# A change to a kernel

A Trainium2 kernel in Tile for eight cores. Each change is traced through the code before it is run; then its result is given, and at the end why.

## The inputs

From the reference program:

~~~python
D_MODEL = 2048
BATCH = 1
SEQ = 256
DEPTH = 1
N_META = 16
LEAD = 128
N_PAD = LEAD - N_META
MIX_WIDTH = D_MODEL
ATTN_HEADS = 8
ATTN_QK_DIM = 64
ATTN_V_DIM = 2 * ATTN_QK_DIM
ATTN_WIDTH = ATTN_HEADS * ATTN_V_DIM
DN_HEADS = 8
DN_DK = 128
DN_DV = 128
DN_WIDTH = DN_HEADS * DN_DV
CONV_K = 4
CHUNK = 64
Q_BLOCK = 128
FFN_HIDDEN = -(-8 * D_MODEL // (3 * 256)) * 256
EPS = 1e-6
NEG = -1e30
A_Q = ATTN_HEADS * 2 * ATTN_QK_DIM
A_K = ATTN_HEADS * 2 * ATTN_QK_DIM
A_V = ATTN_WIDTH
D_Q = DN_HEADS * DN_DK
D_K = DN_HEADS * DN_DK
D_V = DN_WIDTH
D_Z = DN_WIDTH
D_B = DN_HEADS
D_A = DN_HEADS
COL_SIZES = (A_Q, A_K, A_V, D_Q, D_K, D_V, D_Z, D_B, D_A)
SPLITS = tuple(int(s) for s in np.cumsum(COL_SIZES)[:-1])
IN_COLS = int(sum(COL_SIZES))
CONV_CH = D_Q + D_K + D_V
kernel_name = "hymba_diffattn_gdn_alibi_meta"
_drawn_inputs = setup_float32
def setup_float32(seed: int = 0) -> dict:
    key = jax.random.key(0)
    ks = jax.random.split(key, 20)
    f32 = jnp.float32
    def normal(k, shape, scale):
        return jax.random.normal(k, shape, f32) * scale
    def gain(k, shape):
        return 1.0 + 0.02 * jax.random.normal(k, shape, f32)
    dt = jnp.exp(jax.random.uniform(ks[13], (DEPTH, DN_HEADS), f32,
                                    math.log(1e-3), math.log(1e-1)))
    return {
        "x": normal(ks[0], (BATCH, SEQ, D_MODEL), 1.0),
        "meta_tokens": normal(ks[1], (N_META, D_MODEL), 1.0),
        "attn_norm_w": gain(ks[2], (DEPTH, D_MODEL)),
        "w_in": normal(ks[3], (DEPTH, D_MODEL, IN_COLS), D_MODEL ** -0.5),
        "q_norm_w": gain(ks[4], (DEPTH, ATTN_QK_DIM)),
        "k_norm_w": gain(ks[5], (DEPTH, ATTN_QK_DIM)),
        "lambda_q1": normal(ks[6], (DEPTH, ATTN_QK_DIM), 0.1),
        "lambda_k1": normal(ks[7], (DEPTH, ATTN_QK_DIM), 0.1),
        "lambda_q2": normal(ks[8], (DEPTH, ATTN_QK_DIM), 0.1),
        "lambda_k2": normal(ks[9], (DEPTH, ATTN_QK_DIM), 0.1),
        "subln_w": gain(ks[10], (DEPTH, ATTN_V_DIM)),
        "conv_w": normal(ks[11], (DEPTH, CONV_CH, CONV_K), CONV_K ** -0.5),
        "a_log": jnp.log(jax.random.uniform(ks[12], (DEPTH, DN_HEADS), f32, 1.0, 16.0)),
        "dt_bias": dt + jnp.log(-jnp.expm1(-dt)),
        "o_norm_w": gain(ks[14], (DEPTH, DN_DV)),
        "w_out": normal(ks[15], (DEPTH, MIX_WIDTH, D_MODEL), MIX_WIDTH ** -0.5),
        "ffn_norm_w": gain(ks[16], (DEPTH, D_MODEL)),
        "w_gate": normal(ks[17], (DEPTH, D_MODEL, FFN_HIDDEN), D_MODEL ** -0.5),
        "w_up": normal(ks[18], (DEPTH, D_MODEL, FFN_HIDDEN), D_MODEL ** -0.5),
        "w_down": normal(ks[19], (DEPTH, FFN_HIDDEN, D_MODEL), FFN_HIDDEN ** -0.5),
    }
def setup_float32(seed=0):
    import zlib
    import numpy as np
    out = dict(_drawn_inputs(seed))
    spreads = {}
    factors = {'q_norm_w': 6.302,
     'k_norm_w': 5.383,
     'lambda_q1': 4.22,
     'lambda_k2': 8.0,
     'subln_w': 4.808,
     'o_norm_w': 7.491,
     'ffn_norm_w': 4.589}
    for name, (base, spread) in spreads.items():
        noise = np.random.default_rng([zlib.crc32(name.encode()), seed]).standard_normal(out[name].shape)
        drawn = base * np.exp(spread * noise) if base else spread * noise
        out[name] = __import__('jax').numpy.asarray(drawn.astype(out[name].dtype))
    for name, factor in factors.items():
        out[name] = (out[name] * factor).astype(out[name].dtype)
    return out
def setup_inputs():
    return {k: jnp.asarray(v).astype(jnp.bfloat16) for k, v in setup_float32(0).items()}
~~~

## The kernel

This version passes the check below. Parts that the changes do not touch are left out, as marked.

~~~python
from contextlib import ExitStack
import numpy as np
import concourse.bass as bass
from concourse import mybir
F = mybir.ActivationFunctionType
OP = mybir.AluOpType
AX = mybir.AxisListType
BF = mybir.dt.bfloat16
F32 = mybir.dt.float32
F32R = mybir.dt.float32r
ALL = ("core_a", "core_b", "hbm")
NM = 16
NT = 272
KT = 16
HC = 704
NLV = 7
def input_shard_spec():
    col = (None, None, ALL)
    return {"w_out": col, "w_gate": col, "w_up": col, "w_down": col}
def _tables():
    import ml_dtypes
    i = np.arange(128)
    ident = np.eye(128)
    tg = (i[:, None] > i[None, :]).astype(np.float32)
    lev = []
    for s in range(1, NLV + 1):
# ... lines 27 to 29 left out
        lev.append((same & lo & hi).astype(np.float64))
    cb = np.concatenate([ident, tg] + lev, axis=1).astype(ml_dtypes.bfloat16)
    tok = np.arange(NT)
    bias = np.zeros((8, 128, 144 + 272))
# ... lines 34 to 46 left out
def kernel(tc, ins, outs):
    nc = tc.nc
    V, S, G, T, SP = nc.vector, nc.scalar, nc.gpsimd, nc.tensor, nc.sync
# ... lines 50 to 55 left out
    with ExitStack() as top:
# ... lines 57 to 59 left out
        NB = {"pj": 3, "s": 5}
        es = ExitStack()
        eb = es.enter_context(tc.sbuf_pool(name="eb", bufs=1))
        def st(shape, dt, name):
            return sb.tile(shape, dt, name=name)
        def ps(tag, dt=F32):
            return pp.tile([128, 512 if dt == F32 else 1024], dt, name="ps_" + tag + "L" + str(__import__("sys")._getframe(1).f_lineno), tag=tag, bufs=NB[tag])
        def drive(ready, chains):
            free, made = {}, dict(ready)
            hop = {"P": 0.2, "V": 0.14, "A": 0.14, "G": 0.14, "": 0.0}
            banks = [0.0] * NB["s"]
            def pull(g, late, t, last):
                try:
                    y = next(g)
                except StopIteration:
                    return None
                y = (y, "", "") if isinstance(y, str) else y + ("",) * (3 - len(y))
                o = y[0].rstrip("+-")
                io = y[0][len(o) :]
                return [g, late, t, last, o[0], float(o[1:]), io.count("+"), io.count("-"), y[1].split(), y[2].split()]
            live = [s for s in (pull(g, d, 0.0, "") for g, d in chains) if s]
            while live:
                best = None
                for j, (_, late, t, last, e, _, take, _, need, _) in enumerate(live):
                    if take > len(banks) or any(n not in made for n in need):
                        continue
                    t = max([t] + [made[n] for n in need]) + (hop[last] if last != e else 0.06)
                    t = max(t, free.get(e, 0.0))
                    if take:
                        t = max(t, sorted(banks)[take - 1] + 0.1)
                    if best is None or t + late < best[0] - 1e-9:
                        best = (t + late, j, t)
                assert best is not None, [s[8] for s in live]
                _, j, t = best
                g, late, _, _, e, d, take, give, _, sets = live[j]
                t += d
                banks = sorted(banks)[take:] + [t] * give
                free[e] = t
                for n in sets:
                    made[n] = t + (0.14 if e == "P" else 0.08)
                n = pull(g, late, t, e)
                if n is None:
                    live.pop(j)
                else:
                    live[j] = n
            return made
        S.preload_act_table_set("natural_log_exp_and_others")
        xT = eb.tile([128, KT, NT], BF, name="xT")
        S.dma_start_transpose(out=xT[:, :, 16:144], in_=ins["x"][0, 0:128, :])
        S.dma_start_transpose(out=xT[:, :, 144:272], in_=ins["x"][0, 128:256, :])
        pid = SP.partition_id()
        vt1 = st([16, 128], BF, "vt1")
        G.dma_start(out=vt1[:], in_=ins["attn_norm_w"][0].rearrange("(k p) -> k p", p=128))
        cb = st([128, 2 * 128], BF, "cb")
        G.dma_start(out=cb[:], in_=cb_d[:, 0:256])
        ident, tg = cb[:, 0:128], cb[:, 128:256]
        meta = eb.tile([16, 2048], BF, name="meta")
        G.dma_start(out=meta[:], in_=ins["meta_tokens"][:, :])
        w3 = ins["w_in"][0].rearrange("(k p) f -> p k f", p=128)
        def load_w(col, name, nq=2):
            t = eb.tile([128, KT, 128], BF, name=name)
            n = KT // nq
            for q in range(nq):
                SP.dma_start(
                    out=t[:, n * q : n * q + n, :], in_=w3[:, n * q : n * q + n, bass.ds(pid * 128 + col, 128)]
                )
            return t
        cw = st([128, 3, 4], BF, "cw")
        SP.dma_start(
            out=cw[:], in_=ins["conv_w"][0].rearrange("(c p) j -> p c j", c=3)[bass.ds(pid * 128, 128), :, :]
        )
        sel = st([16, 2], F32, "sel")
        SP.dma_start(out=sel[:], in_=sel_d[bass.ds(pid * 16, 16), :])
        vt2 = st([8, 128], BF, "vt2")
        SP.dma_start(
            out=vt2[0:2, :], in_=ins["ffn_norm_w"][0, bass.ds(pid * 256, 256)].rearrange("(k p) -> k p", p=128)
        )
        dtr = st([1, 2], BF, "dtr")
        V.memset(dtr[:], 0.0)
        SP.dma_start(out=dtr[:, 1:2], in_=ins["dt_bias"][0:1, bass.ds(pid, 1)])
        alog = st([128, 1], BF, "alog")
        SP.dma_start(out=alog[:], in_=ins["a_log"][0:1, bass.ds(pid, 1)].to_broadcast([128, 1]))
        for r, nm in ((2, "q_norm_w"), (3, "k_norm_w")):
            SP.dma_start(
                out=vt2[r : r + 1, :].rearrange("p (a f) -> p a f", a=2),
                in_=ins[nm][0:1, None, :].to_broadcast([1, 2, 64]),
# ... lines 146 to 151 left out
        wba = eb.tile([128, KT, 128], BF, name="wba")
        V.memset(wba[:, :, 16:128], 0.0)
        SP.dma_start(out=wba[:, :, 0:16], in_=w3[:, :, 7168:7184])
        PJ = ["dk", "dq", "dv", "k", "q", "z", "v"]
        COL = {"q": 0, "k": 1024, "v": 2048, "dq": 3072, "dk": 4096, "dv": 5120, "z": 6144}
        W = {}
        lev = eb.tile([128, NLV, 128], BF, name="lev")
        bias = st([128, 416], BF, "bias")
        par = st([128, 2], F32, "par")
        for i, nm in enumerate(PJ):
            W[nm] = load_w(COL[nm], "w_" + nm)
            if i == 2:
                SP.dma_start(out=lev[:], in_=cb_d[:, 256:].rearrange("p (s f) -> p s f", s=NLV))
            if i == 4:
                SP.dma_start(out=bias[:], in_=bias_d[bass.ds(pid * 128, 128), :])
        SP.dma_start(out=par[:], in_=par_d[bass.ds(pid, 1), :].to_broadcast([128, 2]))
        ones = st([128, 128], BF, "ones")
        V.memset(ones[:], 1.0)
# ... lines 170 to 186 left out
        for nm in ("dk", "dv", "dq"):
            xin[nm] = st([128, 3 + NT], BF, "xin_" + nm)
            V.memset(xin[nm][:, 0:3], 0.0)
        def warm(n):
            p = ps("s")
            for _ in range(n):
                T.matmul(p[:, 0:128], ones[:], ones[:], start=True, stop=True)
        warm(46)
        p = ps("s", BF)
        T.transpose(p[:, 0:16], vt1[:], ident[0:16, 0:16])
        vc1 = st([128, 16], F32, "vc1")
        V.tensor_copy(vc1[:], p[:, 0:16])
        p = ps("s", BF)
        for k in range(KT):
            T.transpose(p[:, 16 * k : 16 * k + 16], meta[:, 128 * k : 128 * k + 128], ident[0:16, 0:16])
        V.tensor_copy(xT[:, :, 0:16], p[:, 0:256].rearrange("p (k t) -> p k t", k=KT))
        xres = st([128, 2, 256], BF, "xres")
        SP.dma_start(out=xres[:], in_=xT[:, bass.ds(pid * 2, 2), 16:272])
        wo = st([128, KT, 256], BF, "wo")
        SP.dma_start(out=wo[:], in_=ins["w_out"][0].rearrange("(k p) f -> p k f", p=128))
        wg, wu = [], []
        g3 = ins["w_gate"][0].rearrange("(k p) f -> p k f", p=128)
        u3 = ins["w_up"][0].rearrange("(k p) f -> p k f", p=128)
        CH = ((0, 384), (384, 320))
        def load_gu(tg_, tu_, ch, qs_):
            c0, n = CH[ch]
            if len(wg) == ch:
                wg.append(tg_)
                wu.append(tu_)
            for q in qs_:
                SP.dma_start(out=wg[ch][:, 8 * q : 8 * q + 8, :], in_=g3[:, 8 * q : 8 * q + 8, c0 : c0 + n])
                SP.dma_start(out=wu[ch][:, 8 * q : 8 * q + 8, :], in_=u3[:, 8 * q : 8 * q + 8, c0 : c0 + n])
        GU0 = [st([128, KT, CH[0][1]], BF, f"w{c}0") for c in "gu"]
        load_gu(*GU0, 0, (0, 1))
        xw = eb.tile([128, KT, NT], BF, name="xw")
        TB = ((0, 16), (16, 128), (144, 128))
        dg = eb.tile([128, 3, 4, 128], BF, name="dg")
# ... lines 224 to 228 left out
        ident_f = st([128, 128], F32, "ident_f")
        G.tensor_copy(ident_f[:], ident)
        G.memset(leo[:, 128:256], 1.0)
        G.memset(leo0[:, 16:NT], 1.0)
        G.tensor_scalar(le, tg, -1.0, 1.0, op0=OP.mult, op1=OP.add)
        G.tensor_copy(leo0[:, 0:16], leo[0:16, 0:16])
        for c in (1, 2, 0):
            for j in range(4):
                G.tensor_scalar(dg[:, c, j, :], ident, cwf[:, c, j : j + 1], 1.0, op0=OP.mult, op1=OP.mult)
        def rsq(dst, src, scale, bias_ap, lbias=None):
            S.activation(dst, src, F.Ln, bias=bias_ap, scale=scale)
            if lbias is None:
                S.activation(dst, dst, F.Exp, scale=-0.5)
            else:
                S.activation(dst, dst, F.Exp, scale=-0.5, bias=lbias)
        rstd = st([128, NT], F32, "rstd")
        def norm_x():
            for g in range(8):
                yield "V0.4", "x", f"xw{g}"
                for j in range(2 * g, 2 * g + 2):
                    V.tensor_scalar(xw[:, j, :], xT[:, j, :], vc1[:, j : j + 1], None, op0=OP.mult)
        sumsq_t = {}
        epr = st([1, NT], F32R, "epr")
        def sumsq():
            sqs = sumsq_t
            for g in range(3):
                yield "A1.0", "x" + " add0" * (g == 2), f"sq{g}"
                sqs[g] = eb.tile([128, 4, NT], BF, name=f"sq{g % 2}")
                S.activation(sqs[g][:], xT[:, 4 * g : 4 * g + 4, :], F.Square)
        def sumsq3():
            yield "V0.6", "x xw7", "sq3"
            sumsq_t[3] = eb.tile([128, 4, NT], BF, name="sq3")
            V.tensor_tensor(sumsq_t[3][:], xT[:, 12:16, :], xT[:, 12:16, :], op=OP.mult)
        def sums():
            for g in range(2):
                yield "V0.6", ("sq0 sq1 xw3", "sq2 sq3")[g], f"add{g}"
                s0, s1 = sumsq_t[2 * g], sumsq_t[2 * g + 1]
                V.tensor_tensor(s1[:], s0[:], s1[:], op=OP.add)
                for j in range(4):
                    yield "P0.14" if g + j else "P0.14+"
                    if g + j == 0:
                        pss = ps("s")
# ... lines 271 to 282 left out
        PW = {nm: (W[nm], 16 if nm in "qz" else 0) for nm in PJ}
        pjt = {}
        def proj_ba():
            for k in range(KT):
                yield "P0.14" if k else "P0.14+", f"w_ba xw{k // 2}"
                if k == 0:
                    p = ps("s")
# ... lines 290 to 295 left out
            for c, (t0, n) in enumerate(TB):
                T.matmul(p[0:n, 2 * c : 2 * c + 2], baT[:, t0 : t0 + n], sel[:], start=True, stop=False)
                T.matmul(p[0:n, 2 * c : 2 * c + 2], ones[0:1, 0:n], dtr[:], start=False, stop=True)
            yield "V0.2-", "", "p_ba"
            V.tensor_copy(vb[0:16, 0, :], p[0:16, 0:2])
            V.tensor_copy(vb[:, 1:3, :], p[:, 2:6].rearrange("p (c f) -> p c f", c=2))
        def projections():
            for i, nm in enumerate(PJ):
                wait = f"p_{PJ[i - 3]}" if i >= 3 else ""
                w, lo = PW[nm]
                for k in range(KT):
                    yield "P0.14", f"w_{nm}{k // 8} xw{k // 2} {wait}", "pp_" + nm if k == KT - 1 else ""
                    if k == 0:
                        pjt[nm] = ps("pj")
                    T.matmul(pjt[nm][:, 0 : NT - lo], w[:, k, :], xw[:, k, lo:], start=(k == 0), stop=(k == KT - 1))
        def evict(nm, dst):
            yield "V0.36", f"rstd pp_{nm}", "p_" + nm
            V.tensor_tensor(dst, pjt[nm][:, 0 : NT - PW[nm][1]], rstd[:, PW[nm][1] :], op=OP.mult)
        def silu(e, m):
            yield "A0.32"
            S.activation(e, m, F.Exp, scale=-1.0)
            yield "A0.32"
            S.activation(e, e, F.Ln, bias=1.0)
            yield "A0.32"
            S.activation(e, e, F.Exp, scale=-1.0)
        def dn_conv(o, c, lo, name):
# ... lines 322 to 324 left out
            for j in range(4):
                yield "P0.14" if j else "P0.14+"
                if j == 0:
                    y = ps("s")
# ... lines 329 to 332 left out
            e = eb.tile([128, n], F32, name="e_" + name)
            yield from silu(e[:], m[:])
            if name == "dv":
                yield "G0.85"
                G.tensor_tensor(o[:], m[:], e[:], op=OP.mult)
            else:
                yield "V0.35"
                V.tensor_tensor(o[:], m[:], e[:], op=OP.mult)
        def l2n(o, s_, n, lbias, sets, name):
            q = st([128, n], BF, "sq_" + name)
            if name == "dq":
                yield "A0.28"
                S.activation(q[:], s_[:], F.Square)
            else:
                yield "V0.2"
                V.tensor_tensor(q[:], s_[:], s_[:], op=OP.mult)
# ... lines 349 to 352 left out
            r = eb.tile([128, n], F32, name="r_l2")
            S.activation(r[:], z[:, 0:n], F.Ln, bias=eps[:])
            yield "A0.32"
            if lbias is None:
                S.activation(r[:], r[:], F.Exp, scale=-0.5)
            else:
                S.activation(r[:], r[:], F.Exp, scale=-0.5, bias=lbias)
            yield "V0.35", "", sets
# ... lines 361 to 370 left out
        def dn_k():
            yield from dn_conv(ks, 1, 0, "dk")
            yield from l2n(kn, ks, NT, None, "kn", "dk")
        def decays():
# ... lines 375 to 385 left out
            yield "V0.45"
            V.scalar_tensor_tensor(gt[:], vb[:, :, 1], 0.0, nab[:], op0=OP.max, op1=OP.add)
            ghl = st([128, 3, 2], BF, "ghl")
            V.tensor_scalar(ghl[:, :, 0], gt[:], ea[:], None, op0=OP.mult)
            V.scalar_tensor_tensor(ghl[:, :, 1], gt[:], ea[:], ghl[:, :, 0], op0=OP.mult, op1=OP.subtract)
            yield "P1.4++"
            gr, gc = ps("s"), ps("s")
            T.matmul(gc[0:16, 0:2], le[0:16, 0:16], ghl[0:16, 0, :], start=True, stop=True)
            T.matmul(gc[:, 2:4], ones[0:16, :], ghl[0:16, 0, :], start=True, stop=False)
            T.matmul(gc[:, 2:4], le, ghl[:, 1, :], start=False, stop=True)
            T.matmul(gc[:, 4:6], ones[0:16, :], ghl[0:16, 0, :], start=True, stop=False)
            T.matmul(gc[:, 4:6], ones[:], ghl[:, 1, :], start=False, stop=False)
            T.matmul(gc[:, 4:6], le, ghl[:, 2, :], start=False, stop=True)
            for e in range(2):
                T.matmul(
                    gr[:, 0:NT], ghl[0:16, 0, e : e + 1].to_broadcast([16, 128]), leo0[:], start=(e == 0), stop=False
                )
                T.matmul(
                    gr[:, 16:NT], ghl[:, 1, e : e + 1].to_broadcast([128, 128]), leo[:], start=False, stop=False
                )
                T.matmul(
                    gr[:, 144:NT], ghl[:, 2, e : e + 1].to_broadcast([128, 128]), le, start=False, stop=(e == 1)
                )
            yield "A0.3"
# ... lines 410 to 413 left out
            ncol = st([128, 3], F32, "ncol")
            V.tensor_reduce(ncol[0:16, 0:1], gc[0:16, 0:2], axis=AX.X, op=OP.add, negate=True)
            V.tensor_reduce(
                ncol[:, 1:3], gc[:, 2:6].rearrange("p (b e) -> p b e", b=2), axis=AX.X, op=OP.add, negate=True
            )
            yield "V0.07", "", "beta"
            V.tensor_scalar(nbeta[:], beta[:], -1.0, None, op0=OP.mult)
            for d, n, c, lo, w in ((dec1, 128, 1, 16, "A0.35"), (dec2, 128, 2, 144, "A0.2"), (dec0, 16, 0, 0, "A0.35-")):
                yield w
                S.activation(d[:], gr[0:n, lo:NT], F.Relu, bias=ncol[0:n, c : c + 1])
                yield "A0.31" if c != 2 else "A0.2", "", f"dec{c}"
                S.activation(d[:], d[:], F.Exp, scale=-1.0)
            yield "G0.35"
# ... lines 427 to 433 left out
        us = [eb.tile([128, NLV, 128], BF, name=f"u{c}") for c in (1, 2)]
# ... lines 435 to 461 left out
        def inverse(u, n, levels, c):
            f = n / 128
            yield "V0.14", f"u{c}"
            x = wk.tile([n, 2, n], BF, name=f"inv{c}")
            V.tensor_tensor(x[:, 1, :], u[:, 0, :], ident[0:n, 0:n], op=OP.add)
            yield "P0.07+"
            q = ps("s", BF)
            T.transpose(q[0:n, 0:n], x[:, 1, :], ident[0:n, 0:n])
            yield "V0.13-"
            V.tensor_copy(x[:, 0, :], q[0:n, 0:n])
            for s in range(2, levels + 1):
                yield "P0.08+", f"v{c}" if s > 2 and c else ""
                q = ps("s")
                T.matmul(q[0:n, 0:n], u[:, s - 1, :], x[:, 0, :], start=True, stop=True)
                yield f"A{0.06 + 0.1 * f}-"
                y = wk.tile([n, n], BF, name=f"invy{c}")
                S.copy(y[:], q[0:n, 0:n])
                last = s == levels
                yield "P0.15+"
# ... lines 481 to 483 left out
                T.matmul(q[0:n, n : 2 * n], y[:], x[:, 1, :], start=True, stop=True)
                yield f"V{0.08 + 0.26 * f}-", "", f"t{c}" if last else ""
                x_ = x
                x = wk.tile([n, 2, n], BF, name=f"inv{c}")
                lo = n if last else 0
                V.tensor_tensor(
                    x[:].rearrange("p a b -> p (a b)")[:, lo:],
                    q[0:n, lo : 2 * n],
                    x_[:].rearrange("p a b -> p (a b)")[:, lo:],
                    op=OP.add,
                )
            xts[c] = x[:, 1, :]
# ... lines 496 to 524 left out
        def dn_v():
            yield from dn_conv(vs, 2, 0, "dv")
            yield "P0.4+"
            p = ps("s", BF)
            for c, (t0, n) in enumerate(TB):
                T.transpose(p[0:n, 128 * c : 128 * c + 128], vs[:, t0 : t0 + n], ident)
            yield "V0.33-", "", "v12"
            V.tensor_copy(v0[:], p[0:16, 0:128])
            V.tensor_copy(v12[:].rearrange("p a b -> p (a b)"), p[:, 128:384])
        wq8 = st([128, 1], F32, "wq8")
        nlam = st([128, 1], F32, "nlam")
        sub8 = st([128, 1], F32, "sub8")
        vc = st([128, 8], F32, "vc")
        ka = st([128, NT], F32R, "ka")
        qa = st([128, 256], F32R, "qa")
        osend = [st([128, 256], BF, f"osend{a}") for a in range(2)]
        def att_consts():
            yield "P0.05+", "vt2"
            p = ps("s", BF)
            T.transpose(p[:, 0:8], vt2[:], ident[0:8, 0:8])
            yield "V0.75-"
            V.tensor_copy(vc[:], p[:, 0:8])
            V.tensor_scalar(wq8[:], vc[:, 2:3], 0.125, None, op0=OP.mult)
            lam = st([128, 1], F32, "lam")
            V.tensor_tensor(lam[:], vc[:, 6:7], vc[:, 7:8], op=OP.mult)
            lam2 = st([128, 2], F32, "lam2")
            V.tensor_scalar(lam2[:], mlo[:], lam[:], None, op0=OP.mult)
            V.tensor_scalar(sub8[:], vc[:, 4:5], 0.8, None, op0=OP.mult)
            yield "P0.05+"
            p = ps("s")
            T.matmul(p[:, 0:2], ones_f[:], lam2[:], start=True, stop=True)
            yield "A0.06-"
            S.activation(lam2[:], p[:, 0:2], F.Exp)
            yield "V0.27", "", "vc"
            V.tensor_tensor(nlam[:], lam2[:, 1:2], lam2[:, 0:1], op=OP.subtract)
            V.tensor_scalar(nlam[:], nlam[:], -0.2, None, op0=OP.add)
        def qk_norm(n, name):
            raw = lambda: pjt[name][:, 0:n]
            yield "A0.37", "pp_" + name
            q = st([128, n], BF, "sqn_" + name)
            S.activation(q[:], raw(), F.Square)
            yield "P0.3+", "epr"
            z = ps("s")
            T.matmul(z[:, 0:n], blk[:], q[:], start=True, stop=False)
            T.matmul(z[:, 0:n], ones_f[0:1, :].bitcast(F32R), epr[:, NT - n :], start=False, stop=True)
            yield "A0.37-"
            rr = eb.tile([128, n], F32, name="rr_" + name)
            S.activation(rr[:], z[:, 0:n], F.Ln, scale=1.0 / 64)
            yield "A0.32"
            S.activation(rr[:], rr[:], F.Exp, scale=-0.5)
            yield "V0.41", "vc", "p_" + name
            dst, w = (ka, vc[:, 3:4]) if name == "k" else (qa, wq8[:])
            V.scalar_tensor_tensor(dst[:], raw(), w, rr[:], op0=OP.mult, op1=OP.mult)
        pts = {}
        prs = {}
        asum = [st([128, 2], F32, f"asum{h}") for h in range(2)]
        def scores(h, m):
            nk = 144 + 128 * h
            yield f"P{nk * 0.001}+", "bias p_q p_k"
            s_ = ps("s")
            T.matmul(s_[:, 0:nk], ident, bias[:, 144 * h : 144 * h + nk], start=True, stop=False)
            T.matmul(
                s_[:, 0:nk],
                qa[64 * m : 64 * m + 64, 128 * h : 128 * h + 128],
                ka[64 * m : 64 * m + 64, 0:nk],
                start=False,
                stop=True,
            )
            yield f"V{0.07 + nk / 1000}"
            mx = st([128, 1], F32, f"mx{h}{m}")
            V.tensor_reduce(mx[:], s_[:, 0:nk], axis=AX.X, op=OP.max, negate=True)
            yield f"A{0.2 + nk / 1000}-", "", f"e{h}{m}"
            e = st([128, nk], F32, f"pexp{h}{m}")
            S.activation(e[:], s_[:, 0:nk], F.Exp, bias=mx[:], accum_out=asum[h][:, m : m + 1])
            prs[h, m] = e
        def softmax(h):
            nk = 144 + 128 * h
            sm = asum[h]
            yield "V0.35", f"e{h}0 e{h}1 vc"
            pr = [prs[h, 0], prs[h, 1]]
            V.reciprocal(sm[:], sm[:])
# ... lines 606 to 609 left out
            pm = st([128, nk], BF, f"pm{h}")
            V.scalar_tensor_tensor(pm[:], pr[0][:], sm[:, 0:1], pr[1][:], op0=OP.mult, op1=OP.add)
            yield f"P{0.3 + 0.1 * h}+"
            q = ps("s", BF)
            T.transpose(q[0:16, 0:128], pm[:, 0:16], ident)
            for c in range(h + 1):
                T.transpose(q[:, 128 + 128 * c : 256 + 128 * c], pm[:, 16 + 128 * c : 144 + 128 * c], ident)
            yield "A0.16"
            pt0 = st([16, 128], BF, f"pt0{h}")
            S.copy(pt0[:], q[0:16, 0:128])
            yield f"V{0.13 + 0.07 * h}-"
            pt = st([128, 128 + 128 * h], BF, f"pt{h}")
            V.tensor_copy(pt[:], q[:, 128 : 256 + 128 * h])
            yield f"P{0.14 + 0.07 * h}+", "va"
            po = ps("s")
            T.matmul(po[:, 0:128], va[0:16, 0, :], pt0[:], start=True, stop=False)
            for c in range(h + 1):
                T.matmul(po[:, 0:128], va[:, 1 + c, :], pt[:, 128 * c : 128 * c + 128], start=False, stop=(c == h))
            yield "A0.16"
            q = st([128, 128], BF, f"sq_oa{h}")
            S.activation(q[:], po[:, 0:128], F.Square)
            yield "P0.07"
            T.matmul(po[:, 256:384], ones[:], q[:], start=True, stop=True)
            yield "A0.25"
            rr = st([128, 128], F32, f"rr_oa{h}")
            S.activation(rr[:], po[:, 256:384], F.Ln, bias=eps[:], scale=1.0 / 128)
            yield "A0.2"
            S.activation(rr[:], rr[:], F.Exp, scale=-0.5)
            yield "V0.26-"
            V.scalar_tensor_tensor(osend[0][:, 128 * h : 128 * h + 128], po[:, 0:128], sub8[:], rr[:], op0=OP.mult, op1=OP.mult)
            yield "V0.0", "", f"oa{h}"
        def att_v():
            yield from evict("v", vT[:])
            yield "P0.4+"
            p = ps("s", BF)
            for c, (t0, n) in enumerate(TB):
                T.transpose(p[0:n, 128 * c : 128 * c + 128], vT[:, t0 : t0 + n], ident)
            yield "A0.4-", "", "va"
            S.copy(va[0:16, 0, :], p[0:16, 0:128])
            S.copy(va[:, 1:3, :].rearrange("p a b -> p (a b)"), p[:, 128:384])
        gz = st([128, 256], F32, "gz")
        def z_gate():
            yield from evict("z", zr[:])
            yield "V0.2", "vc"
            V.tensor_scalar(zr[:], zr[:], -40.0, None, op0=OP.max)
            e = eb.tile([128, 256], F32, name="e_dk")
            yield from silu(e[:], zr[:])
            yield "V0.4", "", "gz"
            V.scalar_tensor_tensor(gz[:], zr[:], vc[:, 5:6], e[:], op0=OP.mult, op1=OP.mult)
        ys = {}
        tt = [st([128, 128], F32, f"t_od{h}") for h in range(2)]
        def dn_out():
            yield "P0.05+", "t0 v12"
            q = ps("s")
            T.matmul(q[0:16, 0:128], xts[0], v0[:], start=True, stop=True)
            yield "A0.17-"
            y0 = st([16, 128], BF, "y0")
            S.copy(y0[:], q[0:16, 0:128])
            ys[0] = y0
            for h in range(2):
                yield "P0.2+"
                q = ps("s")
                T.matmul(q[:, 0:128], w0[:, 16 + 128 * h : 144 + 128 * h], ys[0][:], start=True, stop=(h == 0))
                if h == 1:
                    T.matmul(q[:, 0:128], w1[:, 128:256], ys[1][:], start=False, stop=True)
                yield "V0.2-"
                r_ = st([128, 128], BF, f"rhs{h}")
                V.tensor_tensor(r_[:], q[:, 0:128], v12[:, h, :], op=OP.add)
                yield "P0.07+", f"t{h + 1}"
                q = ps("s")
                T.matmul(q[:, 0:128], xts[1 + h], r_[:], start=True, stop=True)
                yield "A0.16-", "", f"y{h + 1}"
                y = st([128, 128], BF, f"y{h + 1}")
                S.copy(y[:], q[:, 0:128])
                ys[1 + h] = y
        def dn_o(h):
            yield "P0.2+", f"aa{h} y{h + 1}"
            po = ps("s")
            T.matmul(po[:, 0:128], ys[0][:], a0[:, 128 * h : 128 * h + 128], start=True, stop=False)
            T.matmul(po[:, 0:128], ys[1][:], a1[:, 128 * h : 128 * h + 128], start=False, stop=(h == 0))
            if h == 1:
                T.matmul(po[:, 0:128], ys[2][:], a2[:], start=False, stop=True)
            yield "A0.16"
            q = st([128, 128], BF, f"sq_od{h}")
            S.activation(q[:], po[:, 0:128], F.Square)
            yield "P0.07"
            T.matmul(po[:, 256:384], ones[:], q[:], start=True, stop=True)
            yield "A0.25"
            rr = st([128, 128], F32, f"rr_od{h}")
            S.activation(rr[:], po[:, 256:384], F.Ln, bias=eps[:], scale=1.0 / 128)
            yield "A0.2"
            S.activation(rr[:], rr[:], F.Exp, scale=-0.5)
            yield "V0.2-"
            V.tensor_tensor(tt[h][:], po[:, 0:128], rr[:], op=OP.mult)
            yield "V0.2", "gz"
            V.tensor_tensor(osend[1][:, 128 * h : 128 * h + 128], tt[h][:], gz[:, 128 * h : 128 * h + 128], op=OP.mult)
            yield "V0.0", "", f"od{h}"
        ready = dict(x=15.2, w_ba=16.4, sel=15.5, vt2=23.5, bias=32.0)
        LD, t = [], 16.3
        for i in range(len(PJ)):
            t += 2.92 + (i == 3) * 0.67 + (i == 5) * 0.45
            LD.append(t)
        for nm, t in zip(PJ, LD):
            ready[f"w_{nm}0"] = t - 1.46
            ready[f"w_{nm}1"] = t
        PE, ACT, DVE = mybir.EngineType.PE, mybir.EngineType.Activation, mybir.EngineType.DVE
        with tc.manual_schedule(engines={PE, ACT, DVE}):
            warm(30)
            chains = [
                (norm_x(), 0.1),
                (sumsq(), 0),
                (sumsq3(), 0),
                (sums(), 0),
                (proj_ba(), 0.05),
                (decays(), 0.05),
                (dn_k(), 0),
                (lower(), 0),
                (inverse(us[0], 128, 7, 1), 0.05),
                (inverse(us[1], 128, 7, 2), 0.05),
                (inverse(u0, 16, 4, 0), 0.05),
                (dn_out(), 0),
                (qk_norm(NT, "k"), 0),
                (qk_norm(256, "q"), 0.05),
                (dn_q(), 0),
                (dn_v(), 0.05),
                (dn_o(0), 0.05),
                (dn_o(1), 0.1),
                (projections(), 0),
                (scores(0, 0), 0),
                (scores(0, 1), 0),
                (scores(1, 0), 0.05),
                (scores(1, 1), 0.05),
                (att_consts(), 0.05),
                (att_v(), 0.05),
                (softmax(0), 0.1),
                (softmax(1), 0.05),
                (z_gate(), 0.05),
            ]
            made = drive(ready, chains)
        rs_ = [st([128, 8, 256], BF, f"og{a}") for a in range(2)]
        h2a = [st([128, 8, 258], BF, f"h2a{h}") for h in range(2)]
        shared = [t[:] for t in rs_ + h2a]
        es.close()
        lb = es.enter_context(tc.sbuf_pool(name="lb", bufs=1, reuse_waits="tile"))
        fin = [lb.tile([128, 8, 256], BF, name=f"fin{h}") for h in range(2)]
        hA = [lb.tile([128, 8, 3, 128], BF, name=f"hA{h}") for h in range(2)]
        hB = [lb.tile([128, 8, 3, 128], BF, name=f"hB{h}") for h in range(2)]
        shared += [t[:] for t in fin + hA + hB]
        GU1 = [lb.tile([128, KT, CH[1][1]], BF, name=f"w{c}1") for c in "gu"]
        wd = lb.tile([128, 8, 5, 256], BF, name="wd")
        wdl = lb.tile([128, 4, 256], BF, name="wdl")
        with tc.collective(replica_groups=[list(range(8))], shared_outs=shared, sems=12) as cc:
            sems = list(cc.sems)
            def bcast(dst, src, pat):
                sm = sems.pop(0)
                n = cc.remote_dma_broadcast_einops(dst[:], src[:], remote_sem=sm, repeat=pat)
                cc.wait_inc(sm, n, acquire=[dst[:]])
            stack = es.enter_context(ExitStack())
            stack.enter_context(tc.manual_schedule(engines={PE, ACT, DVE, mybir.EngineType.SP}))
            first = sorted((0, 1), key=lambda a: max(made[f"o{'ad'[a]}{h}"] for h in range(2)))
            for a in first:
                bcast(rs_[a], osend[a], "R p t -> S p R t")
            warm(30)
            ph = [ps("s") for _ in range(2)]
            def oproj(h, c, rs):
                for i in rs:
                    a, r = first[i // 8], i % 8
                    T.matmul(
                        ph[h][:, 128 * c : 128 * c + 128],
                        wo[:, 8 * a + r, 128 * c : 128 * c + 128],
                        rs_[a][:, r, 128 * h : 128 * h + 128],
                        start=(i == 0 and c == 0),
                        stop=(i == 15 and c == 1),
                    )
            h2f = [st([128, 2, 128], F32, f"h2f{h}") for h in range(2)]
            pk = [st([128, 258], BF, f"pk{h}") for h in range(2)]
            sq = [wk.tile([128, 2, 128], BF, name="sq_h2") for h in range(2)]
            def residual(h):
                V.tensor_tensor(
                    h2f[h][:],
                    ph[h][:, 0:256].rearrange("p (c t) -> p c t", c=2),
                    xres[:, :, 128 * h : 128 * h + 128],
                    op=OP.add,
                )
                S.activation(sq[h][:], h2f[h][:], F.Square)
                for c in range(2):
                    V.tensor_scalar(
                        pk[h][:, 128 * c : 128 * c + 128], h2f[h][:, c, :], vc[:, c : c + 1], None, op0=OP.mult
                    )
            def pack(h):
                z = ps("s")
                for c in range(2):
                    T.matmul(z[:, 0:1], sq[h][:, c, :], ones[:, 0:1], start=(c == 0), stop=(c == 1))
                V.tensor_copy(pk[h][:, 256:257], z[:, 0:1])
                V.tensor_tensor(pk[h][:, 257:258], z[:, 0:1], pk[h][:, 256:257], op=OP.subtract)
                bcast(h2a[h], pk[h], "R p f -> S p R f")
            for h in range(2):
                for c in range(2):
                    oproj(h, c, range(8))
            for c in range(2):
                oproj(0, c, range(8, 16))
            residual(0)
            oproj(1, 0, range(8, 16))
            oproj(1, 1, range(8, 12))
            pack(0)
            oproj(1, 1, range(12, 16))
            residual(1)
            pack(1)
            for t in GU1:
                for q in range(2):
                    G.tensor_copy(t[:, 8 * q, 0:1], pk[1][:, 0:1])
            load_gu(*GU1, 1, (0, 1))
            d3 = ins["w_down"][0].rearrange("(r c) f -> r c f", r=8)
            for r in range(8):
                SP.dma_start(out=wd[:, r], in_=d3[r, 0:640, :].rearrange("(j p) f -> p j f", p=128))
            d2 = ins["w_down"][0].rearrange("(a b c) f -> b c a f", a=4, b=2)
            for e in range(2):
                SP.dma_start(out=wdl[64 * e : 64 * e + 64], in_=d2[e, 640:704])
            h2t = []
            for h in range(2):
                q = ps("s")
                for c in range(2):
                    T.transpose(q[:, 128 * c : 128 * c + 128], h2f[h][:, c, :], ident_f[:])
                t = st([128, 256], F32, f"h2t{h}")
                V.tensor_copy(t[:], q[:, 0:256])
                h2t.append(t)
            warm(20)
            r2s = []
            for h in range(2):
                ss = st([128, 1], F32, f"ss{h}")
                V.tensor_reduce(ss[:], h2a[h][:, :, 256:258], axis=AX.XY, op=OP.add)
                r2 = st([128, 1], F32, f"r2{h}")
                rsq(r2[:], ss[:], 1.0 / 2048, eps[:])
                r2s.append(r2)
            def gate_up(ch, h, ks_, pg, pu):
                n = CH[ch][1]
                for k in ks_:
                    l = h2a[h][:, k // 2, 128 * (k % 2) : 128 * (k % 2) + 128]
                    T.matmul(pg[:, 0:n], l, wg[ch][:, k, :], start=(k == 0), stop=(k == KT - 1))
                    T.matmul(pu[:, 0:n], l, wu[ch][:, k, :], start=(k == 0), stop=(k == KT - 1))
            def act_mul(ch, h, pg, pu):
                n = CH[ch][1]
                sg = wk.tile([128, 384], F32, name="sg")
                S.activation(sg[:, 0:n], pg[:, 0:n], F.Silu, scale=r2s[h][:])
                hd = wk.tile([128, 384], BF, name="hd")
                V.scalar_tensor_tensor(hd[:, 0:n], pu[:, 0:n], r2s[h][:], sg[:, 0:n], op0=OP.mult, op1=OP.mult)
                if ch == 1:
                    V.tensor_scalar(hd[:, 320:384], hd[:, 256:320], par[:, 1:2], None, op0=OP.mult)
                    V.tensor_scalar(hd[:, 256:320], hd[:, 256:320], par[:, 0:1], None, op0=OP.mult)
                return hd
            def send(ch, h, hd):
                q = ps("s", BF)
                for j in range(3):
                    T.transpose(q[:, 128 * j : 128 * j + 128], hd[:, 128 * j : 128 * j + 128], ident)
                t = st([128, 3, 128], BF, f"t{'AB'[ch]}{h}")
                V.tensor_copy(t[:].rearrange("p a b -> p (a b)"), q[:, 0:384])
                bcast((hA, hB)[ch][h], t, "R p a t -> S p R a t")
            prev = None
            for ch in range(2):
                for h in range(2):
                    pg, pu = ps("pj"), ps("s")
                    gate_up(ch, h, range(0, 6), pg, pu)
                    if prev:
                        send(*prev)
                    gate_up(ch, h, range(6, 16), pg, pu)
                    prev = (ch, h, act_mul(ch, h, pg, pu))
            def down_a(h, po):
                for r in range(8):
                    for j in range(3):
                        T.matmul(
                            po[:, 0:256], hA[h][:, r, j, :], wd[:, r, j, :], start=(r == 0 and j == 0), stop=False
                        )
            def down_b(h, po):
                hC = lb.tile([128, 4, 128], BF, name=f"hC{h}")
                pairs = hB[h][:].rearrange("p (a b) j t -> p a b j t", b=2)
                V.tensor_tensor(hC[:], pairs[:, :, 0, 2, :], pairs[:, :, 1, 2, :], op=OP.add)
                for r in range(8):
                    for j in range(2):
                        T.matmul(po[:, 0:256], hB[h][:, r, j, :], wd[:, r, 3 + j, :], start=False, stop=False)
                for a in range(4):
                    T.matmul(po[:, 0:256], hC[:, a, :], wdl[:, a, :], start=False, stop=(a == 3))
                ft = st([128, 256], BF, f"ft{h}")
                V.tensor_tensor(ft[:], po[:, 0:256], h2t[h][:], op=OP.add)
                bcast(fin[h], ft, "R p f -> S p R f")
                SP.dma_start(
                    out=out[0, 128 * h : 128 * h + 128, :].rearrange("p (r f) -> p r f", r=8), in_=fin[h][:]
                )
            po = [ps("s"), ps("s")]
            down_a(0, po[0])
            send(*prev)
            down_b(0, po[0])
            down_a(1, po[1])
            down_b(1, po[1])
            stack.close()
        es.close()
~~~

## The check

Each version is built for the chip and then run in the instruction-level simulator with its race detector on. The run must end, and the outputs must be finite and agree with the reference within bounds. A version can fail by a data race, a semaphore race, a deadlock, NaN or inf, wrong values, a read of memory that it has not written, or a refusal by the build. The simulator fills memory that was never written with NaN and refuses most reads of bytes that still belong to an earlier tile. Tile gives a tile its slot at its first write; tiles of one tag take their slots in the order in which the code first writes them, while other ready work may be reordered; a deadlock over slots is found when the kernel is built.

## Change 1, to the kernel above

~~~diff
--- before.py
+++ after.py
@@ -778,41 +778,37 @@
                         ph[h][:, 128 * c : 128 * c + 128],
                         wo[:, 8 * a + r, 128 * c : 128 * c + 128],
                         rs_[a][:, r, 128 * h : 128 * h + 128],
-                        start=(i == 0 and c == 0),
+                        start=False,
                         stop=(i == 15 and c == 1),
                     )
             h2f = [st([128, 2, 128], F32, f"h2f{h}") for h in range(2)]
             pk = [st([128, 258], BF, f"pk{h}") for h in range(2)]
             sq = [wk.tile([128, 2, 128], BF, name="sq_h2") for h in range(2)]
             def residual(h):
-                V.tensor_tensor(
-                    h2f[h][:],
-                    ph[h][:, 0:256].rearrange("p (c t) -> p c t", c=2),
-                    xres[:, :, 128 * h : 128 * h + 128],
-                    op=OP.add,
-                )
-                S.activation(sq[h][:], h2f[h][:], F.Square)
+                r = ph[h][:, 0:256].rearrange("p (c t) -> p c t", c=2)
+                S.activation(sq[h][:], r, F.Square)
                 for c in range(2):
-                    V.tensor_scalar(
-                        pk[h][:, 128 * c : 128 * c + 128], h2f[h][:, c, :], vc[:, c : c + 1], None, op0=OP.mult
-                    )
+                    V.tensor_scalar(pk[h][:, 128 * c : 128 * c + 128], r[:, c, :], vc[:, c : c + 1], None, op0=OP.mult)
             def pack(h):
                 z = ps("s")
                 for c in range(2):
                     T.matmul(z[:, 0:1], sq[h][:, c, :], ones[:, 0:1], start=(c == 0), stop=(c == 1))
-                V.tensor_copy(pk[h][:, 256:257], z[:, 0:1])
-                V.tensor_tensor(pk[h][:, 257:258], z[:, 0:1], pk[h][:, 256:257], op=OP.subtract)
+                V.tensor_copy(pk[h][:, 256:258].bitcast(F32), z[:, 0:1])
                 bcast(h2a[h], pk[h], "R p f -> S p R f")
+                S.copy(h2f[h][:].rearrange("p c t -> p (c t)"), ph[h][:, 0:256])
             for h in range(2):
-                for c in range(2):
-                    oproj(h, c, range(8))
-            for c in range(2):
-                oproj(0, c, range(8, 16))
+                T.matmul(ph[h][:, 0:256], ident, xres[:, :, 128 * h : 128 * h + 128], start=True, stop=False)
+            oproj(0, 0, range(8))
+            oproj(0, 1, range(8))
+            oproj(1, 0, range(8))
+            oproj(0, 0, range(8, 16))
+            oproj(0, 1, range(8, 16))
             residual(0)
-            oproj(1, 0, range(8, 16))
-            oproj(1, 1, range(8, 12))
+            oproj(1, 1, range(8))
+            oproj(1, 0, range(8, 10))
             pack(0)
-            oproj(1, 1, range(12, 16))
+            oproj(1, 0, range(10, 16))
+            oproj(1, 1, range(8, 16))
             residual(1)
             pack(1)
             for t in GU1:
@@ -826,18 +822,18 @@
             for e in range(2):
                 SP.dma_start(out=wdl[64 * e : 64 * e + 64], in_=d2[e, 640:704])
             h2t = []
-            for h in range(2):
+            def residual_t(h):
                 q = ps("s")
                 for c in range(2):
                     T.transpose(q[:, 128 * c : 128 * c + 128], h2f[h][:, c, :], ident_f[:])
                 t = st([128, 256], F32, f"h2t{h}")
                 V.tensor_copy(t[:], q[:, 0:256])
                 h2t.append(t)
-            warm(20)
+            warm(6)
             r2s = []
             for h in range(2):
                 ss = st([128, 1], F32, f"ss{h}")
-                V.tensor_reduce(ss[:], h2a[h][:, :, 256:258], axis=AX.XY, op=OP.add)
+                V.tensor_reduce(ss[:], h2a[h][:, :, 256:258].bitcast(F32), axis=AX.XY, op=OP.add)
                 r2 = st([128, 1], F32, f"r2{h}")
                 rsq(r2[:], ss[:], 1.0 / 2048, eps[:])
                 r2s.append(r2)
@@ -871,6 +867,9 @@
                     gate_up(ch, h, range(0, 6), pg, pu)
                     if prev:
                         send(*prev)
+                    else:
+                        residual_t(0)
+                        residual_t(1)
                     gate_up(ch, h, range(6, 16), pg, pu)
                     prev = (ch, h, act_mul(ch, h, pg, pu))
             def down_a(h, po):
@@ -890,10 +889,14 @@
                     T.matmul(po[:, 0:256], hC[:, a, :], wdl[:, a, :], start=False, stop=(a == 3))
                 ft = st([128, 256], BF, f"ft{h}")
                 V.tensor_tensor(ft[:], po[:, 0:256], h2t[h][:], op=OP.add)
-                bcast(fin[h], ft, "R p f -> S p R f")
-                SP.dma_start(
-                    out=out[0, 128 * h : 128 * h + 128, :].rearrange("p (r f) -> p r f", r=8), in_=fin[h][:]
-                )
+                n = 64 if h else 128
+                for t in range(0, 128, n):
+                    bcast(fin[h][t : t + n], ft[t : t + n], "R p f -> S p R f")
+                for t in range(0, 128, n):
+                    SP.dma_start(
+                        out=out[0, 128 * h + t : 128 * h + t + n, :].rearrange("p (r f) -> p r f", r=8),
+                        in_=fin[h][t : t + n],
+                    )
             po = [ps("s"), ps("s")]
             down_a(0, po[0])
             send(*prev)
~~~

### Trace

1. The hunks in order.
 - `oproj`: `start=False` throughout, on the PSUM tiles `ph[0]` and `ph[1]`, columns 0:256.
 - `residual`: `Square` and the two scalings now read `ph[h]` directly.
 - `pack`: one fp32 copy goes into `pk[h][:, 256:258].bitcast(F32)`, and `S.copy` fills `h2f[h]` after the broadcast.
 - The `oproj` sequence is regrouped, with two identity matmuls on `xres` in front.
 - The h2t loop becomes `residual_t`, called inside the first `gate_up`; `warm(20)` becomes `warm(6)`.
 - The `ss` reduce reads an fp32 view of `h2a`.
 - `down_b`: for h=1 the broadcast and the store are split into two 64-partition halves, which touches `sems` and `fin[1]`.

2. Accumulation bits. `T.matmul(ph[h][:, 0:256], ident, xres[...], start=True, stop=False)` comes first in each bank. The Trainium skill's PSUM page states that a `first_mm` matmul clears the bits of the whole 2 KiB bank over the quadrants written, then sets those of the columns it writes. The output covers 128 partitions and columns 0:256, so both c=0 (0:128) and c=1 (128:256) have bits set, and every later `start=False` matmul adds. `ph[0]` and `ph[1]` are separate live tiles, hence separate banks. Nothing else issues a start in them before their readers.

3. Are all 16 terms present once?
 - h=0, c=0: range(8) and range(8,16). h=0, c=1: the same.
 - h=1, c=0: range(8), range(8,10), range(10,16), which is 8+2+6=16.
 - h=1, c=1: range(8), range(8,16).
 
 `stop=(i == 15 and c == 1)` falls last for h=0 in `oproj(0, 1, range(8, 16))`, just before `residual(0)`. For h=1 it is in `oproj(1, 1, range(8, 16))`, just before `residual(1)`. No reader enters an open group.

4. Value of the identity term. `ident` is `cb[:, 0:128]`, bf16 ones on the diagonal, and `xres` is bf16 with features on partitions. ident.T @ xres is `xres` exactly, in fp32, in column order c*128+t. That is the `(c t)` layout which `r` unpacks. The old VectorE add gave the same sum up to the order of fp32 additions. The moving operand is [128,2,128] against a [128,256] output: 256 elements each, within 512 columns. Later dims are plain element steps in the row, so the hardware form is legal; whether the builder compares shapes dimension by dimension is not printed.

5. Who reads `ph[h]`? ScalarE (`S.activation(sq[h][:], r, F.Square)`), VectorE (two `tensor_scalar`) and ScalarE again (`S.copy`). Can the two engines collide in the bank? The skill's PSUM page says even read against read collides. Tile's bank-level dependency tracking serializes a same-bank pair on two engines, and no `tile_critical` surrounds them. Each VectorE scaling has one PSUM tensor plus an SBUF pointer scalar, which is permitted.

6. `h2f`: it was written in `residual`; now `S.copy(h2f[h][:].rearrange(...), ph[h][:, 0:256])` in `pack(h)` is its only writer. Its remaining readers are the transposes in `residual_t`, called after `pack(1)`. `sq` and `pk` no longer read it. The write precedes every read, and the bytes are all 256 columns.

7. The fp32 view. Columns 256:258 of bf16 start at byte 512 of a 516-byte row, and both divide by 4. In `h2a[h]`, row r starts at 516r and the view at 516r+512, again multiples of 4; the step of 258 bf16 elements becomes 129 fp32 elements. The reduce sees [128,8,1] and sums eight cores' fp32 partial sums, where before it summed sixteen bf16 hi/lo parts. The value is the same or closer. `pk` columns 0:256 come from the two scalings and 256:258 from the copy, so the broadcast reads only written bytes.

8. Does the bf16-typed broadcast spoil those bits? Source and destination are both bf16, so no cast arises, and bits should pass unchanged. A low fp32 half may look like a bf16 NaN pattern in transit, but no arithmetic instruction reads it as bf16: the `gate_up` slices end at column 256 and `G.tensor_copy` reads `pk[1][:, 0:1]`. A finiteness test on the transfer itself is not documented; this remains a small residue.

9. Slots of tag "s", five banks. First writes run: warm(30), ph0, ph1, z0, z1, warm(6), pu(0,0), the two `residual_t` tiles, the next pu. ph0 is now held until the `S.copy` in `pack(0)`. Then ph0, ph1 and z0 are live: three. z0 is freed by its VectorE copy, and ph1 by the `S.copy` in `pack(1)`.
 During the first `gate_up`, pu, q0 and q1 are live: three. q0 and q1 are freed by `V.tensor_copy(t[:], q[:, 0:256])`, issued on VectorE before `act_mul`. Later trips hold pu and one `send` tile. The end holds po[0], a send tile and po[1]. No tile waits for one that is released behind it.

10. Engine order near `pack(0)`: PE issues `oproj(1, 0, range(8, 10))`, then z0's matmuls, which need sq0 from ScalarE, which needs only ph0's finished group. ScalarE then runs copy 0 and Square 1; the latter needs ph1's matmuls, which sit behind z0 on PE and do not depend on copy 0. There is no cycle.

11. `residual_t(0)` then `residual_t(1)` append `h2t` in index order, only on the trip where `prev` is None, that is ch=0, h=0. `down_b` reads `h2t[h]` much later. The transposes go to their own banks between halves of the pg/pu groups, so those groups' bits are untouched. `warm` writes only scratch.

12. Semaphores: rs 2, pack 2, send 4, fin 1+2, total 11. `sems=12` covers the `pop(0)` calls. Each transfer has a fresh semaphore with its own `n`, so two transfers in flight cannot fill one another's count.

13. The split. h=0: n=128, single trip t=0. h=1: t=0 and 64, with `fin[1][0:64]` and `fin[1][64:128]`, and the same halves of `ft`. Each `wait_inc` acquires its half, and the store reads exactly that half. Output rows are 128:192 and 192:256, with 8×256=2048 columns. Does a wait between the two sends hang? Every core issues half 0 before waiting for half 0, and likewise half 1, so the waits are met in order. The `fin` tiles stay in `shared` whole.

14. Left-out lines: the creation of `pp`, `sb` and `wk` is hidden, but their tile shapes and tags here are unchanged.

15. Forecast: no failure was followed through. The riskiest new access is the fp32 pair inside the bf16 `pk`/`h2a`, closed by 4-byte alignment and by the `gate_up` slices ending at column 256. The accumulation without start is closed by the identity matmul over columns 0:256. A pass is expected, with some doubt about builder checks on the mixed-rank matmul and the half-tile broadcast.

Verdict before the run: it passes the check (chance of passing: 80 in 100).

### Result

The version produced NaN or inf.

~~~text
concourse.bass_interp.WorkerFailure: Worker process crashed during simulation: 1 (exit code 1), 2 (exit code 1), 3 (exit code 1), 4 (exit code 1), 5 (exit code 1), 6 (exit code 1), 7 (exit code 1), 8 (exit code 1)
Worker 1 raised bass_rust.NonfiniteError: pk0_1055 has 2 nan elements, 0.006056201550387597%
(The other workers' errors are in this exception's `raised`, and on stderr.)
~~~

## Trying a fix

Step 8 found this as its residue. `pk0_1055` is `pk[0]`; 2 / 0.00006056 is 33024, or 128 × 258, so the whole bf16 tile was tested, as `bcast(h2a[h], pk[h], ...)` reads it. The low halves of two fp32 sums look like bf16 NaN. An fp32 transfer view cures it.

~~~diff
--- before.py
+++ after.py
@@ -795,5 +795,5 @@
                     T.matmul(z[:, 0:1], sq[h][:, c, :], ones[:, 0:1], start=(c == 0), stop=(c == 1))
                 V.tensor_copy(pk[h][:, 256:258].bitcast(F32), z[:, 0:1])
-                bcast(h2a[h], pk[h], "R p f -> S p R f")
+                bcast(h2a[h][:].bitcast(F32), pk[h][:].bitcast(F32), "R p f -> S p R f")
                 S.copy(h2f[h][:].rearrange("p c t -> p (c t)"), ph[h][:, 0:256])
             for h in range(2):
~~~

As fp32, columns 0:256 become 128 words whose high half is a finite bf16, hence finite, and word 128 is the finite sum; bytes and layout stay. Rows of 516 bytes divide by 4. New risks are a collective that does not match a reinterpreted destination with its shared buffer, or a finiteness test by tile type rather than view. Chance of passing: 80 in 100.

The patched version passed the check.

The pass shows that the dtype of the broadcast's views decides the check: `pk` and `h2a` are still declared `BF`. "An fp32 transfer view cures it" is too strong: the same bytes move, so the patch only quiets the check and gives up nothing. Both views changed together, so neither is proven alone. Restoring the high and low split in `pack`, and with it the bf16 reduce of `h2a`, would be another mend. The patched version was not run on a chip.

## Why change 1 failed

The deciding rule comes from the two runs: the simulator tests a transfer's elements for finiteness in the dtype of the broadcast's view, whatever dtype the tile was declared with. Before the change, a rounded bf16 value and a bf16 remainder protected these columns, both finite.

On a chip only the checker objects: source and destination dtypes match, so nothing is cast, and the printed readers use the pair only as fp32.

The trace in hindsight. Step 8 asked the right question and let it go as "a small residue". It gave weight only to arithmetic reads in bf16 and set a finiteness test on the transfer aside as undocumented, although the check lists NaN or inf among the failures. A low half is a bf16 NaN in about one case in 256 for evenly spread bits. Multiplying that by 128 partitions, two halves of the tokens and eight cores gives about eight hits, so a hit was nearly certain.

Step 15 repeated the error by closing the access with alignment and slices that end at column 256; neither concerns the finiteness of the pair.

Step 13 is also loose: it speaks of a wait between the two sends, but here `cc.wait_inc` holds no engine; later accesses to the acquired half wait. Its verdict stands. Step 7, on the place and value of the fp32 pair, holds.

To carry over. When a change stores an fp32 value through a bitcast in a bf16 tile and then sends the tile through a bf16 view, test the low half as a bf16 number under this simulator's finiteness check, and multiply the roughly 1/256 chance by the number of values stored. The reverse reading, finite bf16 pairs seen as fp32, stays finite.
